# A change to a kernel

A Trainium2 kernel in Tile. Each change is traced through the code before it is run; then its result is given, and at the end why.

## The inputs

From the reference program:

~~~python
D_MODEL = 2048
BATCH = 1
SEQ = 1024
DEPTH = 1
GRID_W = 64
PLE_DIM = 256
D_ATTN = 1024
N_HEADS = 8
N_KV_HEADS = 2
HEAD_DIM = D_ATTN // N_HEADS
ROPE_THETA = 10000.0
Q_BLOCK = 128
D_SSM = 1024
SSM_GROUP = 16
N_SSM_GROUPS = D_SSM // SSM_GROUP
SSM_STATE = 64
DT_MIN = 0.001
DT_MAX = 0.1
D_MIX = D_ATTN + D_SSM
D_KV = N_KV_HEADS * HEAD_DIM
IN_SPLITS = (D_ATTN, D_KV, D_KV, D_ATTN, D_SSM, D_SSM)
D_IN = sum(IN_SPLITS)
EPS = 1e-6
kernel_name = "hybrid_gqa_axialrope_bis5_block"
~~~

The reference program's inputs, by name, type and shape:

~~~text
x: float32 [1, 1024, 2048]
p: float32 [1, 1, 1024, 256]
norm_mix: float32 [1, 2048]
w_in: float32 [1, 2048, 4608]
q_norm: float32 [1, 128]
k_norm: float32 [1, 128]
ssm_a_re: float32 [1, 2, 64, 64]
ssm_a_im: float32 [1, 2, 64, 64]
ssm_log_dt: float32 [1, 2, 64]
ssm_b_re: float32 [1, 2, 64, 64, 16]
ssm_b_im: float32 [1, 2, 64, 64, 16]
ssm_c_re: float32 [1, 2, 64, 16, 64]
ssm_c_im: float32 [1, 2, 64, 16, 64]
ssm_d: float32 [1, 1024]
w_glu: float32 [1, 1024, 2048]
b_glu: float32 [1, 2048]
w_out: float32 [1, 2048, 2048]
norm_ple: float32 [1, 2048]
w_ple_gate: float32 [1, 2048, 2048]
w_ple_proj: float32 [1, 256, 2048]
norm_final: float32 [2048]
~~~

## The kernel

This version passes the check below. Parts that the changes do not touch are left out, as marked.

~~~python
import math
from contextlib import ExitStack
import concourse.bass as bass
import concourse.tile as tile
from concourse import mybir
from concourse.masks import make_identity
from concourse._compat import with_exitstack
F32 = mybir.dt.float32
F32R = mybir.dt.float32r
I32 = mybir.dt.int32
ALU = mybir.AluOpType
AF = mybir.ActivationFunctionType
AX = mybir.AxisListType
SEQ = 1024
DM = 2048
KD = 16
HD = 128
NH = 8
NKV = 2
REP = NH // NKV
NG = 64
T = 8
C = 128
EPS = 1e-6
MAGIC = 12582912.0
LN2_HI = 0.693145751953125
LN2_LO = math.log(2.0) - LN2_HI
PI1 = 3.140625
PI2 = 0.0009670257568359375
PI3 = math.pi - PI1 - PI2
NPRM = 57
P_ER, P_EI, P_WR, P_WI, P_WN, P_RC, P_RS, P_CR, P_CI, P_RHO = 0, 8, 16, 24, 32, 40, 47, 54, 55, 56
def ssm_params(nc, pool, are, aim, ldt, sgn, prm):
    v = nc.gpsimd
    count = [0]
    def new():
        count[0] += 1
        return pool.tile([128, NG], F32, name=f"sp{count[0]}", tag="sp", bufs=40)
    def tt(a, b, op, out=None):
        out = new() if out is None else out
        v.tensor_tensor(out, a, b, op)
        return out
    def mul(a, b, out=None):
        return tt(a, b, ALU.mult, out)
    def ts(a, s1, op0, s2=None, op1=None, out=None):
        out = new() if out is None else out
        if s2 is None:
            v.tensor_scalar(out, a, s1, None, op0)
        else:
            v.tensor_scalar(out, a, s1, s2, op0, op1)
        return out
    def stt(a, s, b, op0, op1, out=None):
        return tt(ts(a, s, op0), b, op1, out)
    def rnd(a):
        return ts(ts(a, MAGIC, ALU.add), -MAGIC, ALU.add)
    def horner(x, coefs):
        acc = ts(x, coefs[-1], ALU.mult)
        for c in coefs[-2::-1]:
            acc = stt(acc, c, x, ALU.add, ALU.mult)
        return acc
    def pow2(n):
        t = ts(n, 127.0, ALU.add, 8388608.0, ALU.mult)
        i = pool.tile([128, NG], I32, name=f"spi{count[0]}", tag="spi", bufs=3)
        v.tensor_copy(i, t)
        return i.bitcast(F32)
    def exp_parts(x):
        n = rnd(ts(x, 1.0 / math.log(2.0), ALU.mult))
        r = stt(n, -LN2_HI, x, ALU.mult, ALU.add)
        r = stt(n, -LN2_LO, r, ALU.mult, ALU.add)
        p = horner(r, [1.0 / math.factorial(k) for k in range(1, 9)])
        n1 = ts(n, -126.0, ALU.max, 127.0, ALU.min)
        n2 = ts(tt(n, n1, ALU.subtract), -126.0, ALU.max, 127.0, ALU.min)
        return p, pow2(n1), pow2(n2)
    def cmul(a, b):
        re = tt(mul(a[0], b[0]), mul(a[1], b[1]), ALU.subtract)
        im = tt(mul(a[0], b[1]), mul(a[1], b[0]), ALU.add)
        return re, im
    x = ts(ldt, -250.0, ALU.max, 150.0, ALU.min)
    yield
    p, f1, f2 = exp_parts(x)
    yield
    dt = mul(stt(p, 1.0, f1, ALU.add, ALU.mult), f2)
    lre = ts(are, -1e-4, ALU.min)
    xa = ts(mul(lre, dt), -250.0, ALU.max)
    yield
    p, f1, f2 = exp_parts(xa)
    yield
    f = mul(f1, f2)
    em1 = tt(mul(f, p), ts(f, -1.0, ALU.add), ALU.add)
    rho = ts(em1, 1.0, ALU.add)
    yield
    th = mul(aim, dt)
    k = rnd(ts(th, 1.0 / math.pi, ALU.mult))
    r = stt(k, -PI1, th, ALU.mult, ALU.add)
    r = stt(k, -PI2, r, ALU.mult, ALU.add)
    r = stt(k, -PI3, r, ALU.mult, ALU.add)
    yield
    half = ts(k, 0.5, ALU.mult)
    d = tt(half, rnd(half), ALU.subtract)
    sg1 = stt(d, -8.0, d, ALU.mult, ALU.mult)
    sg = ts(sg1, 1.0, ALU.add)
    yield
    w = mul(r, r)
    q = horner(w, [(-1.0) ** j / math.factorial(2 * j + 1) for j in range(1, 7)])
    sn = mul(stt(q, 1.0, r, ALU.add, ALU.mult), sg)
    yield
    cm = horner(w, [(-1.0) ** j / math.factorial(2 * j) for j in range(1, 8)])
    cm1 = tt(mul(cm, sg), sg1, ALU.add)
    cs = ts(cm1, 1.0, ALU.add)
    yield
    l1 = tt(mul(em1, cs), cm1, ALU.add)
    li = mul(rho, sn)
    lr = mul(rho, cs)
    den = tt(mul(lre, lre), mul(aim, aim), ALU.add)
    rden = new()
    nc.vector.reciprocal(rden, den)
    yield
    def col(j):
        return prm[:, :, j]
    mul(tt(mul(l1, lre), mul(li, aim), ALU.add), rden, col(P_CR))
    mul(tt(mul(li, lre), mul(l1, aim), ALU.subtract), rden, col(P_CI))
    yield
    rho2 = mul(rho, rho)
    rho4 = mul(rho2, rho2)
    mul(rho4, rho4, col(P_RHO))
    ph = (cs, sn)
    for _ in range(3):
        ph = cmul(ph, ph)
        yield
    conj = (ph[0], ts(ph[1], -1.0, ALU.mult))
    rot = (ph[0], ts(ph[1], sgn, ALU.mult))
    for j in range(7):
        yield
        v.tensor_copy(col(P_RC + j), rot[0])
        v.tensor_copy(col(P_RS + j), rot[1])
        if j < 6:
            rot = cmul(rot, rot)
    lam = (lr, li)
    one = new()
    v.memset(one, 1.0)
    zero = new()
    v.memset(zero, 0.0)
    e = (one, zero)
    fw, bw = slice(0, 64), slice(64, 128)
    for n in range(T + 1):
        yield
        if n < T:
            for part, t in ((fw, T - 1 - n), (bw, n)):
                v.tensor_copy(prm[part, :, P_WR + t], e[0][part])
                v.tensor_copy(prm[part, :, P_WI + t], e[1][part])
                ts(e[1][part], -1.0, ALU.mult, out=prm[part, :, P_WN + t])
        if n > 0:
            g = cmul(e, conj)
            yield
            for part, t in ((fw, T - n), (bw, n - 1)):
                v.tensor_copy(prm[part, :, P_ER + t], g[0][part])
                v.tensor_copy(prm[part, :, P_EI + t], g[1][part])
        if n < T:
            e = cmul(e, lam) if n else lam
class Kernel:
    NBIG = 33
    BUFS = {
        "W": 2, "tab": 1, "E": 1, "WT": 1, "r1": 1, "r2": 1, "vr": 1, "z": 1,
        "tz": 2, "tq": 1, "ta": 1, "tb": 1, "tc": 1,
    }
    XRAW = ("tz", "tz", "tq", "ta", "tb", "tc")
    CYCLE = ("W", "W", "tab", "E", "WT", "r1", "r2", "vr", "z")
    W_DMA, W_SPLIT = 4, 2
    SSM_PERIOD = 13
    def __init__(self, ctx, tc, ins, out):
        self.tc, self.nc, self.ctx = tc, tc.nc, ctx
        self.i, self.out = ins, out
        def pool(name, **kw):
            return ctx.enter_context(tc.tile_pool(name=name, **kw))
        self.const = pool("const", bufs=1)
        self.big = pool("big", bufs=self.NBIG)
        self.wp = pool("wp", bufs=4)
        self.sm = pool("sm", bufs=1)
        self.ps = pool("ps", bufs=1, space=bass.MemoryType.PSUM)
        self.dr = pool("dr", bufs=1, space=bass.MemoryType.DRAM)
        self.ncyc = 0
        self.bgs = []
    def bg(self, gen):
        self.bgs.append(gen)
    def tick(self):
        for g in list(self.bgs):
            try:
                next(g)
            except StopIteration:
                self.bgs.remove(g)
    def drain(self):
        while self.bgs:
            self.tick()
    def b4(self, name, shape=(128, SEQ), dt=F32):
        return self.big.tile(list(shape), dt, name=name, tag="big")
    def t2k(self, tag, shape=(128, 512), dt=F32):
        pool = self.sm if tag in self.XRAW else self.sp
        return pool.tile(list(shape), dt, name=tag, tag=tag, bufs=self.BUFS[tag])
    def cyc(self, tags=CYCLE):
        self.ncyc += 1
        return self.t2k(tags[(self.ncyc - 1) % len(tags)])
    def psA(self, name):
        return self.ps.tile([128, SEQ], F32, name=name, tag="A", bufs=2)
    def psC(self, name, shape=(128, 512)):
        return self.ps.tile(list(shape), F32, name=name, tag="C", bufs=4)
    @staticmethod
    def half(h):
        return slice(512 * h, 512 * h + 512)
    def split(self, H, L, src, scale=None):
        nc = self.nc
        if scale is None:
            nc.scalar.copy(H, src)
            nc.vector.tensor_tensor(L, src, H.bitcast(F32), ALU.subtract)
        else:
            nc.scalar.activation(H, src, AF.Copy, scale=scale)
            nc.vector.scalar_tensor_tensor(L, src, scale, H.bitcast(F32), ALU.mult, ALU.subtract)
    def rsqrt(self, ss, n, width, out):
        nc = self.nc
        v, r, t = (self.t2k(tag)[:, :width] for tag in ("ta", "tb", "tc"))
        nc.vector.tensor_scalar(v, ss, 1.0 / n, EPS, ALU.mult, ALU.add)
        nc.scalar.activation(r, v, AF.Sqrt)
        nc.vector.reciprocal(r, r)
        nc.vector.tensor_tensor(t, r, r, ALU.mult)
        nc.vector.tensor_tensor(t, t, v, ALU.mult)
        nc.vector.tensor_scalar(t, t, -0.5, 1.5, ALU.mult, ALU.add)
        nc.vector.tensor_tensor(out, r, t, ALU.mult)
    def w_plan(self):
        q = []
        def tile_(w, nk):
            q.extend((w[:, 128 * j : 128 * min(j + 4, nk)], min(4, nk - j)) for j in range(0, nk, 4))
        w_in = self.i["w_in"]
        first = self.order[:2]
        for j in range(4):
            for kind, n in first:
                q.append((w_in[self.COL[kind] + n, :, self.half(j)], 4))
        for kind, n in self.order[2:]:
            tile_(w_in[self.COL[kind] + n], KD)
        for _ in range(2):
# ... lines 239 to 249 left out
    def w_dma(self):
        src, k = self.wq[len(self.w_raw)]
        raw = self.wp.tile([128, 512], F32, name="wraw", tag="wraw", bufs=3)
        self.nc.sync.dma_start(raw[:, : k * 128], src)
        self.w_raw.append(raw)
    def w_split(self):
        n = len(self.w_hl)
        k = self.wq[n][1]
        H = self.wp.tile([128, 4, 128], F32R, name="wH", tag="wH", bufs=4)
        L = self.wp.tile([128, 4, 128], F32R, name="wL", tag="wL", bufs=4)
        self.split(H[:, :k], L[:, :k], self.w_raw[n].rearrange("p (k m) -> p k m", m=128)[:, :k])
        self.w_raw[n] = None
        self.w_hl.append((H, L))
    def w_next(self):
        n = self.wi
        while len(self.w_raw) < min(n + self.W_DMA + 1, len(self.wq)):
            while len(self.w_hl) < len(self.w_raw) - 2:
                self.w_split()
            self.w_dma()
        while len(self.w_hl) < min(n + self.W_SPLIT + 1, len(self.wq)):
            self.w_split()
        self.wi += 1
        r = self.w_hl[n]
        self.w_hl[n] = None
        return r
    def consts(self):
        nc, c = self.nc, self.const
        self.vec = c.tile([128, 80], F32, name="vec")
        nc.sync.dma_start(self.vec, self.i["vec"])
        self.g_mix = self.vec[:, 0:16]
        self.g_ple = self.vec[:, 16:32]
        self.g_fin = self.vec[:, 32:48]
        self.b_glu = self.vec[:, 48:64]
        self.g_q = self.vec[:, 64:65]
        self.g_k = self.vec[:, 65:66]
        self.ident = c.tile([128, 128], F32, name="ident")
        make_identity(nc, self.ident)
        self.ones = c.tile([128, 128], F32, name="ones")
        nc.gpsimd.memset(self.ones, 1.0)
        self.mask = c.tile([128, C], F32, name="mask")
        nc.gpsimd.memset(self.mask, 1.0)
        nc.gpsimd.memset(self.mask[0:64, 0:1], 0.0)
        nc.gpsimd.memset(self.mask[64:128, C - 1 : C], 0.0)
        self.dT = c.tile([64, NG], F32, name="dT")
        self.rope_t = c.tile([128, 2, 64], F32, name="rope_t")
        self.Bm = []
        for j in range(2):
            t = c.tile([128, 2, 2, 48], F32, name=f"Bm{j}")
            nc.gpsimd.memset(t, 0.0)
            self.Bm.append(t)
        self.rq = c.tile([128, NH * T], F32, name="rq")
        self.rqs = c.tile([128, NH * T], F32, name="rqs")
        self.xsq = c.tile([128, SEQ], F32, name="xsq")
    def scratch(self):
        def d(name, shape=(128, SEQ)):
            return self.dr.tile(list(shape), F32, name=name)
        self.d_u = [d(f"d_u{n}", (T, 128, C)) for n in range(8)]
        self.d_y = [d(f"d_y{n}", (T, 128, C)) for n in range(8)]
        self.d_ga = [d(f"d_ga{n}") for n in range(8)]
        self.d_gs = [d(f"d_gs{n}") for n in range(8)]
        self.d_q = [d(f"d_q{n}") for n in range(NH)]
        self.d_k = [d(f"d_k{n}") for n in range(NKV)]
        self.d_v = [d(f"d_v{n}") for n in range(NKV)]
        self.d_o = [d(f"d_o{n}") for n in range(NH)]
        self.d_h = [[d(f"d_h{f}_{n}", (128, 512)) for n in range(KD)] for f in range(2)]
        self.d_prm = d("d_prm", (128, NG, NPRM))
    def x_dma(self, k):
        if k >= KD:
            return
        for h in range(2):
            xt = self.xp.tile([128, 512], F32, name="xraw", tag="xraw", bufs=10)
            self.nc.sync.dma_start(xt, self.i["xT"][k][:, self.half(h)])
            self.xraw.append(xt)
    def x_split(self, k):
        nc = self.nc
        H = self.b4(f"hH{k}", dt=F32R)
        L = self.b4(f"hL{k}", dt=F32R)
        self.hH.append(H)
        self.hL.append(L)
        for h in range(2):
            s = self.half(h)
            xt = self.xraw.pop(0)
            self.split(H[:, s], L[:, s], xt, self.g_mix[:, k : k + 1])
            if k == 0:
                nc.scalar.activation(self.xsq[:, s], xt, AF.Square)
            else:
                sq = self.xp.tile([128, 512], F32, name="xq", tag="xq", bufs=4)
                eng = nc.vector if h else nc.gpsimd
                if h:
                    nc.scalar.activation(sq, xt, AF.Square)
                else:
                    nc.gpsimd.tensor_tensor(sq, xt, xt, ALU.mult)
                eng.tensor_tensor(self.xsq[:, s], self.xsq[:, s], sq, ALU.add)
    def x_rstd(self):
        nc = self.nc
        pcs = [self.psC("xss") for _ in range(2)]
        for h in range(2):
            nc.tensor.matmul(pcs[h], self.ones, self.xsq[:, self.half(h)], start=True, stop=True)
        for h in range(2):
            self.rsqrt(pcs[h], DM, 512, self.xsq[:, self.half(h)])
        self.rstd = self.xsq
    def mm_k(self, ps, w, kk, k):
        nc = self.nc
        H, L = w
        rH, rL = self.hH[k], self.hL[k]
        for h in range(2):
            s = self.half(h)
            nc.tensor.matmul(ps[h], H[:, kk, :], rH[:, s], start=(k == 0), stop=False)
            nc.tensor.matmul(ps[h], H[:, kk, :], rL[:, s], start=False, stop=False)
        for h in range(2):
            nc.tensor.matmul(ps[h], L[:, kk, :], rH[:, self.half(h)], start=False, stop=(k == KD - 1))
    def psA2(self, name):
        t = self.psA(name)
        return [t[:, 0:512], t[:, 512:1024]]
    def inproj(self, kind, n, ps=None):
        ps = self.psA2(f"z{kind}{n}") if ps is None else ps
        for k in range(KD):
            if k % 4 == 0:
                w = self.w_next()
            self.mm_k(ps, w, k % 4, k)
            self.tick()
        self.bg(getattr(self, "fin_" + kind)(n, ps))
    def evac(self, ps, h):
        z = self.t2k("tz")
        self.nc.vector.tensor_tensor(z, ps[h], self.rstd[:, self.half(h)], ALU.mult)
        return z, self.half(h)
    def fin_u(self, j, ps):
        for h in range(2):
            z, s = self.evac(ps, h)
            yield
            self.nc.sync.dma_start(
                self.d_u[j][4 * h : 4 * h + 4].rearrange("t f c -> f t c"), z.rearrange("p (t c) -> p t c", t=4)
            )
    def fin_gate(self, dst, ps):
        for h in range(2):
            z, s = self.evac(ps, h)
            self.nc.scalar.activation(z, z, AF.Silu)
            yield
            yield
            self.nc.sync.dma_start(dst[:, s], z)
    def fin_ga(self, j, ps):
        return self.fin_gate(self.d_ga[j], ps)
    def fin_gs(self, j, ps):
        return self.fin_gate(self.d_gs[j], ps)
    def fin_v(self, j, ps):
        nc = self.nc
        for h in range(2):
            z, s = self.evac(ps, h)
            yield
            pc = self.psC("vtr")
            for b in range(4):
                nc.tensor.transpose(pc[:, 128 * b : 128 * b + 128], z[:, 128 * b : 128 * b + 128], self.ident)
            o = self.t2k("tq")
            nc.scalar.copy(o, pc)
            yield
            nc.sync.dma_start(self.d_v[j][:, s], o)
    def rope_ap(self, which, p, h):
        n = p.stop - p.start
        if p.start < 64:
            return self.rope_t[p, which, 0:16][:, None, :, None].to_broadcast((n, 4, 16, 8))
        a = self.rope_t[p, which, 32 * h : 32 * h + 32].rearrange("p (t j) -> p t j", t=4)
        return a[:, :, None, :].to_broadcast((n, 4, 16, 8))
    def rope(self, z, g, dst, h):
        nc = self.nc
        def v4(a):
            return a.rearrange("p (t b j) -> p t b j", t=4, j=8)
        nc.vector.tensor_scalar(z, z, g, None, ALU.mult)
        t2 = self.t2k("ta")
        for a in range(4):
            b = a ^ 1
            nc.sync.dma_start(t2[32 * b : 32 * b + 32], z[32 * a : 32 * a + 32])
        yield
        yield
        yield
        for p in (slice(0, 64), slice(64, 128)):
            nc.vector.tensor_tensor(v4(t2[p]), v4(t2[p]), self.rope_ap(1, p, h), ALU.mult)
        for p in (slice(0, 64), slice(64, 128)):
            nc.vector.tensor_tensor(v4(z[p]), v4(z[p]), self.rope_ap(0, p, h), ALU.mult)
        nc.vector.tensor_tensor(z, z, t2, ALU.add)
        yield
        yield
        nc.sync.dma_start(dst, z)
    def fin_q(self, j, ps):
        nc = self.nc
        for h in range(2):
            z, s = self.evac(ps, h)
            sq = self.t2k("tq")
            nc.scalar.activation(sq, z, AF.Square)
            yield
            yield
            pc = self.psC("qss")
            for b in range(4):
                nc.tensor.matmul(
                    pc[:, b : b + 1], sq[:, 128 * b : 128 * b + 128], self.ones[:, 0:1], start=True, stop=True
                )
            nc.vector.tensor_copy(self.rq[:, T * j + 4 * h : T * j + 4 * h + 4], pc[:, 0:4])
            yield from self.rope(z, self.g_q, self.d_q[j][:, s], h)
        if j == NH - 1:
            self.rsqrt(self.rq, HD, NH * T, self.rqs)
            nc.vector.tensor_scalar(self.rqs, self.rqs, HD ** -0.5, None, ALU.mult)
            nc.vector.tensor_scalar(self.rq, self.rqs, -1.0, None, ALU.mult)
    def fin_k(self, j, ps):
        nc = self.nc
        for h in range(2):
            z, s = self.evac(ps, h)
            sq = self.t2k("tq")
            nc.scalar.activation(sq, z, AF.Square)
            yield
            yield
            pc = self.psC("kss")
            nc.tensor.matmul(pc, self.ones, sq, start=True, stop=True)
            self.rsqrt(pc, HD, 512, sq)
            nc.vector.tensor_tensor(z, z, sq, ALU.mult)
            yield
            yield from self.rope(z, self.g_k, self.d_k[j][:, s], h)
    def params(self, pool):
        nc = self.nc
        src = {}
        for k in ("a_re", "a_im", "ldt"):
            src[k] = pool.tile([128, NG], F32, name=k)
            nc.sync.dma_start(src[k], self.i[k])
        nc.sync.dma_start(self.dT[32:48], self.i["dT"])
        nc.sync.dma_start(self.rope_t, self.i["rope"])
        sgn = pool.tile([128, 1], F32, name="sgn")
        nc.gpsimd.memset(sgn[0:64], 1.0)
        nc.gpsimd.memset(sgn[64:128], -1.0)
        prm = pool.tile([128, NG, NPRM], F32, name="prm")
        yield from ssm_params(nc, pool, src["a_re"], src["a_im"], src["ldt"], sgn, prm)
        nc.sync.dma_start(self.d_prm, prm)
    def ssm_load(self, b):
        sm, nc = self.sp, self.nc
        pb = sm.tile([128, 2, NPRM], F32, name="pb", tag="pb", bufs=2)
        nc.sync.dma_start(pb, self.d_prm[:, 2 * b : 2 * b + 2, :])
        bc = sm.tile([128, 2, 4, 16], F32, name="bc", tag="bc", bufs=2)
        nc.sync.dma_start(bc, self.i["bc"][:, 2 * b : 2 * b + 2])
        return pb, bc
    def ssm_outer(self, dst, xr, xi, pb, cols):
        gp, sm = self.nc.gpsimd, self.sp
        sh = (128, 2, T, 16)
        m1 = sm.tile([128, 2, T, 16], F32, name="m1", tag="p1", bufs=1)
        m2 = sm.tile([128, 2, T, 16], F32, name="m2", tag="p2", bufs=1)
        def wide(a):
            return a[:, :, None, :].to_broadcast(sh)
        def pw(j):
            return pb[:, :, j : j + T][:, :, :, None].to_broadcast(sh)
        for ri, (ja, jb, op) in enumerate(cols):
            gp.tensor_tensor(m1, wide(xr), pw(ja), ALU.mult)
            gp.tensor_tensor(m2, wide(xi), pw(jb), ALU.mult)
            gp.tensor_tensor(dst[:, ri].rearrange("p g (t h) -> p g t h", t=T), m1, m2, op)
    def ssm_E(self, b, pb, bc):
        sm, gp = self.sp, self.nc.gpsimd
        m1 = sm.tile([128, 2, 16], F32, name="m1", tag="p1", bufs=1)
        m2 = sm.tile([128, 2, 16], F32, name="m2", tag="p2", bufs=1)
        bb = sm.tile([128, 2, 2, 16], F32, name="bb", tag="bb", bufs=1)
        cr, ci = (pb[:, :, j : j + 1].to_broadcast((128, 2, 16)) for j in (P_CR, P_CI))
        for ri, (x, y, op) in enumerate(((cr, ci, ALU.subtract), (ci, cr, ALU.add))):
            gp.tensor_tensor(m1, bc[:, :, 0], x, ALU.mult)
            gp.tensor_tensor(m2, bc[:, :, 1], y, ALU.mult)
# ... lines 508 to 511 left out
        E = self.t2k("E", (128, 2, 2, 128))
        self.ssm_outer(E, bb[:, 0], bb[:, 1], pb, ((P_ER, P_EI, ALU.subtract), (P_EI, P_ER, ALU.add)))
        return E
    def ssm_W(self, b, pb, bc):
        sm, gp = self.sp, self.nc.gpsimd
        W = self.t2k("W", (128, 2, 2, 128))
        self.ssm_outer(W, bc[:, :, 2], bc[:, :, 3], pb, ((P_WR, P_WI, ALU.subtract), (P_WN, P_WR, ALU.subtract)))
        dd = sm.tile([64, 2, 16], F32, name="dd", tag="dd", bufs=1)
        gp.tensor_tensor(
            dd[32:48],
            self.ident[32:48, 32:48][:, None, :].to_broadcast((16, 2, 16)),
            self.dT[32:48, 2 * b : 2 * b + 2][:, :, None].to_broadcast((16, 2, 16)),
            ALU.mult,
        )
        tab = self.t2k("tab", (128, 2, 2, C))
        gp.memset(tab[:, 0, :, 0:1], 1.0)
        gp.memset(tab[:, 1, :, 0:1], 0.0)
        t1 = sm.tile([128, 2, 2, C // 2], F32, name="tb1", tag="p1", bufs=1)
        t2 = sm.tile([128, 2, 2, C // 2], F32, name="tb2", tag="p2", bufs=1)
        for j in range(7):
# ... lines 532 to 534 left out
            rs = pb[:, :, P_RS + j][:, None, :, None].to_broadcast(sh)
            a, c_, s_ = tab[:, :, :, 0:n], t1[:, :, :, 0:n], t2[:, :, :, 0:n]
            gp.tensor_tensor(c_, a, rc, ALU.mult)
            gp.tensor_tensor(s_, a, rs, ALU.mult)
            gp.tensor_tensor(tab[:, 0, :, n : 2 * n], c_[:, 0], s_[:, 1], ALU.subtract)
            gp.tensor_tensor(tab[:, 1, :, n : 2 * n], c_[:, 1], s_[:, 0], ALU.add)
        d0 = sm.tile([128, 2, C], F32, name="d0", tag="d0", bufs=1)
# ... lines 542 to 549 left out
    def ssm_WT(self, E):
        nc = self.nc
        tr = self.psC("etr", (128, 2, 2, 128))
        for ri in range(2):
            for g in range(2):
                nc.tensor.transpose(tr[:, ri, g, :], E[:, ri, g, :], self.ident)
        WT = self.t2k("WT", (128, 2, 2, 128))
        nc.scalar.copy(WT, tr)
        return WT
    def ssm_U(self, b):
        U = self.sp.tile([128, 2, C], F32, name="U", tag="U", bufs=2)
        j, g0 = b // 4, (b % 4) * 32
        for g in range(2):
            self.nc.sync.dma_start(U[:, g, :], self.d_u[j][:, g0 + 16 * g : g0 + 16 * g + 16, :])
        return U
    def ssm(self):
        nc, sm = self.nc, self.sp
        sh = (128, 2, 2 * C)
        nb = NG // 2
        ld = [self.ssm_load(0), self.ssm_load(1)]
        yield
        E = self.ssm_E(0, *ld[0])
        Wn = self.ssm_W(0, *ld[0])
        U = self.ssm_U(0)
        for _ in range(6):
            yield
        WT = self.ssm_WT(E)
        for _ in range(6):
            yield
        def f(a):
            return a.rearrange("p g c -> p (g c)")
        for b in range(nb):
# ... lines 582 to 584 left out
            V = self.psC("V", sh)
            for g in range(2):
                for ri in range(2):
                    nc.tensor.matmul(V[:, ri, C * g : C * g + C], WT[:, ri, g, :], U[:, g, :], start=True, stop=True)
            kp = self.psC("kp", (128, 2, T, 16))
            for g in range(2):
                for ri in range(2):
                    nc.tensor.matmul(kp[0:48, g], Bm[:, ri, g, :], W[:, ri, g, :], start=(ri == 0), stop=(ri == 1))
            cs = f(tab[:, 0])[:, None, :].to_broadcast(sh)
            sn = f(tab[:, 1])[:, None, :].to_broadcast(sh)
            t1, t2, vr, z = (self.t2k(tag, sh) for tag in ("r1", "r2", "vr", "z"))
            nc.vector.tensor_tensor(t1, V, cs, ALU.mult)
            nc.vector.tensor_tensor(t2, V, sn, ALU.mult)
            nc.vector.tensor_tensor(vr[:, 0], t1[:, 0], t2[:, 1], ALU.add)
            nc.vector.tensor_tensor(vr[:, 1], t1[:, 1], t2[:, 0], ALU.subtract)
            df = f(d0)
            N = 2 * C
            for r in range(2):
                nc.vector.tensor_tensor_scan(
                    z[0:64, r, 1:N], df[0:64, 0 : N - 1], vr[0:64, r, 0 : N - 1], 0.0, op0=ALU.mult, op1=ALU.add
                )
                nc.vector.tensor_tensor_scan(
                    z[64:128, r, 0 : N - 1][:, ::-1],
                    df[64:128, 1:N][:, ::-1],
                    vr[64:128, r, 1:N][:, ::-1],
                    0.0,
                    op0=ALU.mult,
# ... lines 612 to 616 left out
            k0 = sm.tile([16, 2, 16], F32, name="k0", tag="k0", bufs=1)
            nc.vector.tensor_tensor(k0, kp[32:48, :, 0, :], dd[32:48], ALU.add)
            ks = sm.tile([48, 2, T, 16], F32, name="ks", tag="ks", bufs=1)
# ... lines 620 to 622 left out
            if b + 1 < nb:
                E = self.ssm_E(b + 1, *ld[(b + 1) % 2])
            u1, u2 = self.t2k("r1", sh), self.t2k("r2", sh)
            nc.vector.tensor_tensor(u1, z, cs, ALU.mult)
            nc.vector.tensor_tensor(u2, z, sn, ALU.mult)
            S = self.t2k("vr", sh)
# ... lines 629 to 635 left out
            kd = self.dr.tile([16, 2, 240], F32, name="kd", tag="kd", bufs=3)
            nc.sync.dma_start(kd[:, :, 0:128], ks[0:16].rearrange("p g t h -> p g (t h)"))
            nc.sync.dma_start(kd[:, :, 128:240], ks[32:48, :, 1:T, :].rearrange("p g t h -> p g (t h)"))
            if b + 1 < nb:
                Un = self.ssm_U(b + 1)
# ... lines 641 to 643 left out
            M = sm.tile([128, 2, 128], F32, name="M", tag="M", bufs=1)
            for g in range(2):
                src = kd[:, g, :]
                nc.sync.dma_start(M[:, g, :], bass.AP(kd.tensor, src.offset, [[16, T], [480, 16], [1, 128]]))
            left -= 1
            yield
            if b + 1 < nb:
                WT = self.ssm_WT(E)
            left -= 1
            yield
            left -= 1
            yield
            Y = self.psC("Y", (128, 2, C))
            for g in range(2):
                nc.tensor.matmul(Y[:, g], M[:, g, :], U[:, g, :], start=True, stop=False)
                for ri in range(2):
                    nc.tensor.matmul(
                        Y[:, g], W[:, ri, g, :], S[:, ri, C * g : C * g + C], start=False, stop=(ri == 1)
                    )
            ys = sm.tile([128, 2, C], F32, name="ys", tag="ys", bufs=2)
            nc.scalar.copy(ys, Y)
            left -= 1
            yield
            j, g0 = b // 4, (b % 4) * 32
            for g in range(2):
                nc.sync.dma_start(self.d_y[j][:, g0 + 16 * g : g0 + 16 * g + 16, :], ys[:, g, :])
            if b + 2 < nb:
                ld[b % 2] = self.ssm_load(b + 2)
            if b + 1 < nb:
                U = Un
            while left > 0:
                left -= 1
                yield
    def load_split(self, name, src):
        H, L = self.b4(name + "H", dt=F32R), self.b4(name + "L", dt=F32R)
        raws = []
        for h in range(2):
            raw = self.cyc()
            self.nc.sync.dma_start(raw, src[:, self.half(h)])
            raws.append(raw)
        for h in range(2):
            yield
            self.split(H[:, self.half(h)], L[:, self.half(h)], raws[h])
        self.att[name] = (H, L)
    def load_ga(self, h):
        ga = self.b4(f"ga{h}")
        self.nc.sync.dma_start(ga, self.d_ga[h])
        self.att[f"ga{h}"] = ga
    def attn_scores(self, b):
        nc, sm = self.nc, self.sp
        h, t = b // T, b % T
        qH, qL = self.att[f"q{h}"]
        kH, kL = self.att[f"k{h // REP}"]
        S = self.psA(f"S{h}_{t}")
        qs = slice(C * t, C * t + C)
        for n in range(2):
            s = self.half(n)
            nc.tensor.matmul(S[:, s], qH[:, qs], kH[:, s], start=True, stop=False)
            nc.tensor.matmul(S[:, s], qH[:, qs], kL[:, s], start=False, stop=False)
        for n in range(2):
            s = self.half(n)
            nc.tensor.matmul(S[:, s], qL[:, qs], kH[:, s], start=False, stop=True)
        col = T * h + t
        mx = sm.tile([128, 4], F32, name="mx", tag="mx", bufs=6)
        return S, mx, col
    def attn_max(self, S, mx, col):
        nc = self.nc
        nc.vector.reduce_max(mx[:, 0:1], S, axis=AX.X)
        nc.vector.tensor_tensor(mx[:, 1:2], mx[:, 0:1], self.rq[:, col : col + 1], ALU.mult)
    def attn_exp(self, S, mx, col):
        P = self.b4(f"P{col}")
        self.nc.scalar.activation(
            P, S, AF.Exp, bias=mx[:, 1:2], scale=self.rqs[:, col : col + 1], accum_out=mx[:, 2:3]
        )
        return P, mx
    def attn_norm(self, P, mx):
        nc = self.nc
        nc.scalar.activation(P[:, 512:1024], P[:, 512:1024], AF.Copy, scale=mx[:, 3:4])
        nc.vector.tensor_scalar(P[:, 0:512], P[:, 0:512], mx[:, 3:4], None, ALU.mult)
    def attn_tr(self, P, PT, bi):
        nc = self.nc
        for hf in range(2):
            pc = self.psC("ptr", (128, 4, 128))
            for b in range(4):
                nc.tensor.transpose(pc[:, b], P[:, 512 * hf + 128 * b : 512 * hf + 128 * b + 128], self.ident)
            H, L = PT[hf]
            o = slice(128 * bi, 128 * bi + 128)
            nc.scalar.copy(H[:, :, o], pc)
            nc.vector.tensor_tensor(L[:, :, o], pc, H[:, :, o].bitcast(F32), ALU.subtract)
    def attn_pv(self, o, PT, h, hf):
        nc = self.nc
        vH, vL = self.att[f"v{h // REP}"]
        H, L = PT[hf]
        for k in range(4):
            kt = 4 * hf + k
            ks = slice(128 * kt, 128 * kt + 128)
            nc.tensor.matmul(o, vH[:, ks], H[:, k], start=(kt == 0), stop=False)
            nc.tensor.matmul(o, vH[:, ks], L[:, k], start=False, stop=False)
            nc.tensor.matmul(o, vL[:, ks], H[:, k], start=False, stop=(kt == 7))
    def attn_first(self):
        yield from self.load_split("k0", self.d_k[0])
        yield from self.load_split("q0", self.d_q[0])
        yield from self.load_split("v0", self.d_v[0])
        self.load_ga(0)
    def attn_next(self, h):
        if h % REP == 0:
            yield from self.load_split(f"k{h // REP}", self.d_k[h // REP])
            yield from self.load_split(f"v{h // REP}", self.d_v[h // REP])
        yield from self.load_split(f"q{h}", self.d_q[h])
        self.load_ga(h)
    def attention(self):
        nc = self.nc
        NB = NH * T
        P, PT = {}, {}
        for b in range(NB + 4):
# ... lines 759 to 778 left out
            if b < NB:
                P[b] = self.attn_exp(*st)
            else:
                yield b - NB
            c = b - 4
            if c >= 0:
                h, pr = c // T, (c % T) // 2
                if c % 2 == 0:
                    self.o_ps = self.psC("pv", (128, 256))
                self.attn_pv(self.o_ps, PT[c // 2], h, c % 2)
                if c % 2 == 1:
                    del PT[c // 2]
                    ga = self.att[f"ga{h}"]
                    s = slice(256 * pr, 256 * pr + 256)
                    nc.vector.tensor_tensor(ga[:, s], self.o_ps, ga[:, s], ALU.mult)
                    if pr == 3:
                        nc.sync.dma_start(self.d_o[h], ga)
            self.tick()
    def hl(self, name):
        return self.b4(name, (128, 2, 512), F32R)
    def mm_half(self, ps, nk, xs):
        nc = self.nc
        for k in range(nk):
            if k % 4 == 0:
                H, L = self.w_next()
# ... lines 804 to 806 left out
            x = xs[k]
            nc.tensor.matmul(ps, H[:, k % 4], x[:, 0], start=(k == 0), stop=False)
            nc.tensor.matmul(ps, H[:, k % 4], x[:, 1], start=False, stop=False)
            nc.tensor.matmul(ps, L[:, k % 4], x[:, 0], start=False, stop=(k == nk - 1))
            if k % 2:
                self.tick()
    def rstd_half(self, acc, out):
        pc = self.psC("hss")
        self.nc.tensor.matmul(pc, self.ones, acc, start=True, stop=True)
        self.rsqrt(pc, DM, 512, out)
    def y_load(self, hf):
        raw = []
        for j in range(8):
            t = self.cyc()
            self.nc.sync.dma_start(
                t.rearrange("p (t c) -> p t c", t=4),
                self.d_y[j][4 - 4 * hf : 8 - 4 * hf].rearrange("t f c -> f t c"),
            )
            raw.append(t)
        return raw
    def y_gelu(self, raw):
        for t in raw:
            self.nc.scalar.activation(t, t, AF.Gelu_apprx_tanh)
    def y_split(self, hf, raw, yg):
        for j in range(8):
            x = self.hl(f"yg{hf}_{j}")
            v = x.rearrange("p r (t c) -> p r t c", t=4)
            self.split(v[:, 0], v[:, 1], raw[j].rearrange("p (t c) -> p t c", t=4)[:, ::-1, :])
            yg[j] = x
            yield
    def o_load(self, hf, mix, js=range(8)):
        for j in js:
            t = self.cyc()
            self.nc.sync.dma_start(t, self.d_o[j][:, self.half(hf)])
            yield
            yield
            x = self.hl(f"ma{hf}_{j}")
            self.split(x[:, 0], x[:, 1], t)
            mix[j] = x
    def fin_glu(self, hf, n, pv, pg, gs, mix):
        nc = self.nc
        sg = self.t2k("tz")
        nc.scalar.activation(sg, pg, AF.Sigmoid, bias=self.b_glu[:, n + 8 : n + 9])
        nc.vector.scalar_tensor_tensor(sg, pv, self.b_glu[:, n : n + 1], sg, ALU.add, ALU.mult)
        nc.vector.tensor_tensor(sg, sg, gs, ALU.mult)
        yield
        x = self.hl(f"ms{hf}_{n}")
        self.split(x[:, 0], x[:, 1], sg)
        mix[8 + n] = x
    def fin_h(self, hf, n, ph, xr, hg):
# ... lines 857 to 862 left out
        if n == 0:
            nc.scalar.activation(acc, xr, AF.Square)
        else:
            s2 = self.t2k("tz")
            nc.scalar.activation(s2, xr, AF.Square)
            nc.gpsimd.tensor_tensor(acc, acc, s2, ALU.add)
        yield
        nc.sync.dma_start(self.d_h[hf][n], xr)
    def fin_g(self, hf, n, pg, pp, ho, hp):
        nc = self.nc
        acc = self.xsq[:, 512:1024]
        t = self.t2k("tz")
        nc.vector.tensor_tensor(t, pg, self.xsq[:, 0:512], ALU.mult)
        nc.scalar.activation(t, t, AF.Sigmoid)
# ... lines 877 to 885 left out
    def finish(self, hf, hs):
        nc = self.nc
        acc = self.xsq[:, 512:1024]
        self.rstd_half(acc, acc)
        for n in range(16):
            o = self.t2k("tz" if hf == 0 else "tz")
            nc.vector.scalar_tensor_tensor(o, hs[n], self.g_fin[:, n : n + 1], acc, ALU.mult, ALU.mult)
            nc.sync.dma_start(self.out[n][:, self.half(hf)], o)
            yield
    def p_load(self, hf, pT):
        for k in range(2):
            t = self.cyc()
            self.nc.sync.dma_start(t, self.i["pT"][k][:, self.half(hf)])
            yield
            x = self.hl(f"pt{hf}_{k}")
            self.split(x[:, 0], x[:, 1], t)
            pT[k] = x
# ... lines 903 to 943 left out
    COL = {"q": 0, "k": 8, "v": 10, "ga": 12, "u": 20, "gs": 28}
# ... lines 945 to 951 left out
    def run(self):
# ... lines 953 to 957 left out
        xpool = self.tc.tile_pool(name="xp", bufs=1)
# ... lines 959 to 977 left out
        prm_pool = self.tc.tile_pool(name="prm", bufs=1)
# ... lines 979 to 994 left out
        for i, (kind, j) in enumerate(self.order[3:]):
            if i == 5:
                assert params not in self.bgs
                prm_pool.__exit__(None, None, None)
                self.sp = self.ctx.enter_context(self.tc.tile_pool(name="ssm", bufs=1))
# ... lines 1000 to 1023 left out
def kernel_body(ctx: ExitStack, tc: tile.TileContext, ins: dict, out: bass.AP):
    with tc.manual_schedule():
        Kernel(ctx, tc, ins, out).run()
# ... lines 1027 to 1029 left out
    def tok(m):
        d = m.shape[-1]
        return m.reshape(C, T, d).transpose(2, 1, 0).reshape(d // 128, 128, SEQ)
    def w(m):
        k, n = m.shape
        return m.reshape(k // 128, 128, n // 128, 128).transpose(2, 1, 0, 3).reshape(n // 128, 128, k)
    def vec(v):
        return v.reshape(-1, 128).T
    def st(m):
        return m.transpose(0, 2, 1).reshape(128, NG)
# ... lines 1040 to 1076 left out
def unlayout(o):
    import numpy as np
    return np.ascontiguousarray(o.reshape(DM, T, C).transpose(2, 1, 0).reshape(1, SEQ, DM))
_INS = ["xT", "pT", "w_in", "w_glu", "w_out", "w_gate", "w_proj", "vec", "dT", "a_re", "a_im", "ldt", "bc", "rope"]
def kernel(**inputs):
# ... lines 1082 to 1088 left out
    for name in _INS:
        arr = laid[name]
        arrays[f"in_{name}_dram"] = arr
        aps[name] = nc.dram_tensor(
            f"in_{name}_dram", arr.shape, _mybir.dt.from_np(arr.dtype), kind="ExternalInput"
        ).ap()
    out = nc.dram_tensor("out_0_dram", (KD, 128, SEQ), _mybir.dt.float32, kind="ExternalOutput").ap()
# ... lines 1096 to 1100 left out
~~~

## The check

Each version is built for the chip and then run in the instruction-level simulator with its race detector on. The run must end, and the outputs must be finite and agree with the reference within bounds. A version can fail by a data race, a semaphore race, a deadlock, NaN or inf, wrong values, a read of memory that it has not written, or a refusal by the build. The simulator fills memory that was never written with NaN and refuses most reads of bytes that still belong to an earlier tile. Tile gives a tile its slot at its first write; tiles of one tag take their slots in the order in which the code first writes them, while other ready work may be reordered; a deadlock over slots is found when the kernel is built.

## Change 1, to the kernel above

~~~diff
--- before.py
+++ after.py
@@ -31,7 +31,7 @@
 NPRM = 57
 P_ER, P_EI, P_WR, P_WI, P_WN, P_RC, P_RS, P_CR, P_CI, P_RHO = 0, 8, 16, 24, 32, 40, 47, 54, 55, 56
 def ssm_params(nc, pool, are, aim, ldt, sgn, prm):
-    v = nc.gpsimd
+    v = nc.vector
     count = [0]
     def new():
         count[0] += 1
@@ -50,13 +50,17 @@
             v.tensor_scalar(out, a, s1, s2, op0, op1)
         return out
     def stt(a, s, b, op0, op1, out=None):
-        return tt(ts(a, s, op0), b, op1, out)
+        out = new() if out is None else out
+        v.scalar_tensor_tensor(out, a, s, b, op0, op1)
+        return out
     def rnd(a):
         return ts(ts(a, MAGIC, ALU.add), -MAGIC, ALU.add)
     def horner(x, coefs):
         acc = ts(x, coefs[-1], ALU.mult)
-        for c in coefs[-2::-1]:
+        for n, c in enumerate(coefs[-2::-1]):
             acc = stt(acc, c, x, ALU.add, ALU.mult)
+            if n % 3 == 2:
+                yield
         return acc
     def pow2(n):
         t = ts(n, 127.0, ALU.add, 8388608.0, ALU.mult)
@@ -67,7 +71,7 @@
         n = rnd(ts(x, 1.0 / math.log(2.0), ALU.mult))
         r = stt(n, -LN2_HI, x, ALU.mult, ALU.add)
         r = stt(n, -LN2_LO, r, ALU.mult, ALU.add)
-        p = horner(r, [1.0 / math.factorial(k) for k in range(1, 9)])
+        p = yield from horner(r, [1.0 / math.factorial(k) for k in range(1, 9)])
         n1 = ts(n, -126.0, ALU.max, 127.0, ALU.min)
         n2 = ts(tt(n, n1, ALU.subtract), -126.0, ALU.max, 127.0, ALU.min)
         return p, pow2(n1), pow2(n2)
@@ -77,13 +81,13 @@
         return re, im
     x = ts(ldt, -250.0, ALU.max, 150.0, ALU.min)
     yield
-    p, f1, f2 = exp_parts(x)
+    p, f1, f2 = yield from exp_parts(x)
     yield
     dt = mul(stt(p, 1.0, f1, ALU.add, ALU.mult), f2)
     lre = ts(are, -1e-4, ALU.min)
     xa = ts(mul(lre, dt), -250.0, ALU.max)
     yield
-    p, f1, f2 = exp_parts(xa)
+    p, f1, f2 = yield from exp_parts(xa)
     yield
     f = mul(f1, f2)
     em1 = tt(mul(f, p), ts(f, -1.0, ALU.add), ALU.add)
@@ -101,10 +105,10 @@
     sg = ts(sg1, 1.0, ALU.add)
     yield
     w = mul(r, r)
-    q = horner(w, [(-1.0) ** j / math.factorial(2 * j + 1) for j in range(1, 7)])
+    q = yield from horner(w, [(-1.0) ** j / math.factorial(2 * j + 1) for j in range(1, 7)])
     sn = mul(stt(q, 1.0, r, ALU.add, ALU.mult), sg)
     yield
-    cm = horner(w, [(-1.0) ** j / math.factorial(2 * j) for j in range(1, 8)])
+    cm = yield from horner(w, [(-1.0) ** j / math.factorial(2 * j) for j in range(1, 8)])
     cm1 = tt(mul(cm, sg), sg1, ALU.add)
     cs = ts(cm1, 1.0, ALU.add)
     yield
@@ -123,6 +127,7 @@
     rho2 = mul(rho, rho)
     rho4 = mul(rho2, rho2)
     mul(rho4, rho4, col(P_RHO))
+    v = nc.gpsimd
     ph = (cs, sn)
     for _ in range(3):
         ph = cmul(ph, ph)
@@ -161,9 +166,9 @@
     NBIG = 33
     BUFS = {
         "W": 2, "tab": 1, "E": 1, "WT": 1, "r1": 1, "r2": 1, "vr": 1, "z": 1,
-        "tz": 2, "tq": 1, "ta": 1, "tb": 1, "tc": 1,
+        "tz": 2, "tq": 2, "zz": 1, "t4": 1,
     }
-    XRAW = ("tz", "tz", "tq", "ta", "tb", "tc")
+    XRAW = ("tz", "tq", "zz", "t4")
     CYCLE = ("W", "W", "tab", "E", "WT", "r1", "r2", "vr", "z")
     W_DMA, W_SPLIT = 4, 2
     SSM_PERIOD = 13
@@ -216,7 +221,9 @@
             nc.vector.scalar_tensor_tensor(L, src, scale, H.bitcast(F32), ALU.mult, ALU.subtract)
     def rsqrt(self, ss, n, width, out):
         nc = self.nc
-        v, r, t = (self.t2k(tag)[:, :width] for tag in ("ta", "tb", "tc"))
+        vr = self.t2k("t4", (128, 2, 512))
+        v, r = vr[:, 0, :width], vr[:, 1, :width]
+        t = self.t2k("tq")[:, :width]
         nc.vector.tensor_scalar(v, ss, 1.0 / n, EPS, ALU.mult, ALU.add)
         nc.scalar.activation(r, v, AF.Sqrt)
         nc.vector.reciprocal(r, r)
@@ -299,6 +306,7 @@
             self.Bm.append(t)
         self.rq = c.tile([128, NH * T], F32, name="rq")
         self.rqs = c.tile([128, NH * T], F32, name="rqs")
+        self.rk = c.tile([128, T], F32, name="rk")
         self.xsq = c.tile([128, SEQ], F32, name="xsq")
     def scratch(self):
         def d(name, shape=(128, SEQ)):
@@ -409,59 +417,73 @@
             return self.rope_t[p, which, 0:16][:, None, :, None].to_broadcast((n, 4, 16, 8))
         a = self.rope_t[p, which, 32 * h : 32 * h + 32].rearrange("p (t j) -> p t j", t=4)
         return a[:, :, None, :].to_broadcast((n, 4, 16, 8))
-    def rope(self, z, g, dst, h):
+    def rope(self, z, g, dst):
         nc = self.nc
         def v4(a):
             return a.rearrange("p (t b j) -> p t b j", t=4, j=8)
         nc.vector.tensor_scalar(z, z, g, None, ALU.mult)
-        t2 = self.t2k("ta")
+        yield
+        yield
+        t2 = self.t2k("t4", (128, SEQ))
         for a in range(4):
             b = a ^ 1
             nc.sync.dma_start(t2[32 * b : 32 * b + 32], z[32 * a : 32 * a + 32])
-        yield
-        yield
-        yield
-        for p in (slice(0, 64), slice(64, 128)):
-            nc.vector.tensor_tensor(v4(t2[p]), v4(t2[p]), self.rope_ap(1, p, h), ALU.mult)
-        for p in (slice(0, 64), slice(64, 128)):
-            nc.vector.tensor_tensor(v4(z[p]), v4(z[p]), self.rope_ap(0, p, h), ALU.mult)
-        nc.vector.tensor_tensor(z, z, t2, ALU.add)
+        for _ in range(4):
+            yield
+        for h in range(2):
+            s = self.half(h)
+            for p in (slice(0, 64), slice(64, 128)):
+                nc.vector.tensor_tensor(v4(t2[p, s]), v4(t2[p, s]), self.rope_ap(1, p, h), ALU.mult)
+                nc.vector.tensor_tensor(v4(z[p, s]), v4(z[p, s]), self.rope_ap(0, p, h), ALU.mult)
+                yield
+            nc.vector.tensor_tensor(z[:, s], z[:, s], t2[:, s], ALU.add)
         yield
         yield
         nc.sync.dma_start(dst, z)
+    def sumsq(self, ps):
+        nc = self.nc
+        z = self.t2k("zz", (128, SEQ))
+        sqs = []
+        for h in range(2):
+            s = self.half(h)
+            nc.vector.tensor_tensor(z[:, s], ps[h], self.rstd[:, s], ALU.mult)
+            sq = self.t2k("tq")
+            nc.scalar.activation(sq, z[:, s], AF.Square)
+            sqs.append(sq)
+        yield
+        yield
+        yield
+        pc = self.psC("qss")
+        for t in range(T):
+            sq = sqs[t // 4][:, 128 * (t % 4) : 128 * (t % 4) + 128]
+            nc.tensor.matmul(pc[:, t : t + 1], sq, self.ones[:, 0:1], start=True, stop=True)
+        return z, pc
     def fin_q(self, j, ps):
         nc = self.nc
-        for h in range(2):
-            z, s = self.evac(ps, h)
-            sq = self.t2k("tq")
-            nc.scalar.activation(sq, z, AF.Square)
-            yield
-            yield
-            pc = self.psC("qss")
-            for b in range(4):
-                nc.tensor.matmul(
-                    pc[:, b : b + 1], sq[:, 128 * b : 128 * b + 128], self.ones[:, 0:1], start=True, stop=True
-                )
-            nc.vector.tensor_copy(self.rq[:, T * j + 4 * h : T * j + 4 * h + 4], pc[:, 0:4])
-            yield from self.rope(z, self.g_q, self.d_q[j][:, s], h)
+        z, pc = yield from self.sumsq(ps)
+        nc.vector.tensor_copy(self.rq[:, T * j : T * j + T], pc[:, 0:T])
+        yield from self.rope(z, self.g_q, self.d_q[j])
         if j == NH - 1:
             self.rsqrt(self.rq, HD, NH * T, self.rqs)
             nc.vector.tensor_scalar(self.rqs, self.rqs, HD ** -0.5, None, ALU.mult)
             nc.vector.tensor_scalar(self.rq, self.rqs, -1.0, None, ALU.mult)
     def fin_k(self, j, ps):
         nc = self.nc
-        for h in range(2):
-            z, s = self.evac(ps, h)
-            sq = self.t2k("tq")
-            nc.scalar.activation(sq, z, AF.Square)
-            yield
-            yield
-            pc = self.psC("kss")
-            nc.tensor.matmul(pc, self.ones, sq, start=True, stop=True)
-            self.rsqrt(pc, HD, 512, sq)
-            nc.vector.tensor_tensor(z, z, sq, ALU.mult)
-            yield
-            yield from self.rope(z, self.g_k, self.d_k[j][:, s], h)
+        z, pc = yield from self.sumsq(ps)
+        nc.vector.tensor_copy(self.rk, pc[:, 0:T])
+        self.rsqrt(self.rk, HD, T, self.rk)
+        for h in range(2):
+            dg = self.t2k("tq", (128, 4, 128))
+            for b in range(4):
+                t = 4 * h + b
+                nc.vector.tensor_scalar(dg[:, b], self.ident, self.rk[:, t : t + 1], None, ALU.mult)
+            yield
+            yield
+            pc = self.psC("kbc")
+            nc.tensor.matmul(pc, self.ones, dg.rearrange("p b c -> p (b c)"), start=True, stop=True)
+            nc.vector.tensor_tensor(z[:, self.half(h)], pc, z[:, self.half(h)], ALU.mult)
+            yield
+        yield from self.rope(z, self.g_k, self.d_k[j])
     def params(self, pool):
         nc = self.nc
         src = {}
@@ -660,7 +682,7 @@
                     nc.tensor.matmul(
                         Y[:, g], W[:, ri, g, :], S[:, ri, C * g : C * g + C], start=False, stop=(ri == 1)
                     )
-            ys = sm.tile([128, 2, C], F32, name="ys", tag="ys", bufs=2)
+            ys = sm.tile([128, 2, C], F32, name="ys", tag="ys", bufs=1)
             nc.scalar.copy(ys, Y)
             left -= 1
             yield
~~~

### Trace

1. Hunks in order.
- `ssm_params`: `v = nc.vector`; `stt` becomes one `scalar_tensor_tensor`; `horner` and `exp_parts` become generators; `v = nc.gpsimd` again before `ph`. Tags `sp` (40), `spi` (3).
- `BUFS`/`XRAW`: `ta`, `tb`, `tc` go; `tq` 2 slots, `zz` 1, `t4` 1, all in pool `sm`.
- `rsqrt`: `v`, `r` are two halves of one `t4` tile; `t` comes from `tq`.
- `consts`: new `rk` [128, 8].
- `rope`: full width [128, 1024], `t2` from `t4`, more yields.
- New `sumsq`: `z` in `zz`, two `tq` tiles, one `psC` tile with 8 single-column matmuls.
- `fin_q`, `fin_k` use `sumsq`; `fin_k` scales keys through `dg` (`tq`) and `psC("kbc")`.
- `ssm`: `ys` goes to `bufs=1`.

2. Engine switch. Does `v = nc.gpsimd` reach the helpers? `v` is a local of `ssm_params` and the nested functions read it at call time, so `cmul` and the copies after that line run on GpSimd. The returned values come back through `yield from`. Every vector operand is a [128, 64] SBUF tile starting at partition 0, with immediate scalars. The vector `tensor_copy(i, t)` to int32 converts (n+127)·2^23 with n+127 ≤ 254, an exact fp32 integer under 2^31. `rnd` is still two instructions with an fp32 tile between them. The fused `stt` computes `(a op0 s) op1 b`, which is the old order of operations.

3. Slots of `sp`. The fused `stt` allocates one tile instead of two, so live ranges shrink. `lre` lives from its write to `mul(li, lre)`. Tile releases a slot after the tile's last reader, so 40 slots limit the number live at once, and that number is no larger than before.

4. Does `params` finish in time for `assert params not in self.bgs`? Added yields: `exp_parts` has 8 coefficients, 7 loop trips, yields at n=2 and 5, so 2 each and 4 for both calls. Sine has 6 coefficients, 5 trips, 1 yield. Cosine has 7, 6 trips, 2 yields. That is 7 more. Old count: 11 before the `ph` loop, 3, 7, then 9+8=17, which totals 38. New count: 45 yields, 46 ticks. Five `inproj` calls of 16 ticks precede `i == 5`, 80 ticks, provided `params` starts by that loop. Its start is in left-out lines of `run`. The margin is at least 34 ticks.

5. Space. Old `sm`: tz 2×2 + tq 2 + ta, tb, tc 6 = 12 KiB. New: tz 4 + tq 4 + zz 4 + t4 4 = 16 KiB, +4096 B. `ys` is 2×128×4 = 1024 B per slot, −1024 B in `sp`. `rk` adds 32 B or its padding. Net about +3 KiB. Partial total in the ssm phase: big 33×4096 = 135168; wp 3×2048+8×2048 = 22528; sm 16384; const about 7.5 KiB (xsq 4096, Bm 1536, ident, ones, mask, rope_t 2048, the rest about 1100, so closer to 8800 B). `sp`: nine 2 KiB slots 18432; p1, p2 2048; U 2048; M, d0, ys, ks 4096; pb 912+, bc 1024, bb 256, dd 128, k0 128, mx 96+: about 29200. Sum: 135168+22528+16384+8800+29200 = 212080 B. The Trainium skill, "SBUF — State Buffer", gives about 208 KiB usable, 212992 B. About 900 B remain before padding, the builder's exact limit and any tiles in the left-out lines. This cannot be closed exactly; it is the tightest point. The `xp` phase (28 KiB `xp`, about 26 KiB `prm`) depends on left-out lifetimes.

6. Tick count of a finisher against the 16 ticks of `inproj`. `fin_q`: `sumsq` 3 yields, `rope` 2+4+4+2 = 12, in all 15; the 16th `next` issues `dma_start(dst, z)` and ends. It fits exactly before the following `bg`. `fin_k`: 3 + 2×3 + 12 = 21 yields, so it overlaps the next finisher by 6 ticks.

7. Does that overlap deadlock on `zz` (1 slot)? If `fin_k(0)` is followed at once by `fin_k(1)` or `fin_q`, the new `z` write is emitted on VectorE at tick 17 and waits for the release of the old `z`, whose rope instructions are emitted later on VectorE, ticks 17 to 21, and its DMA at 22. Under `manual_schedule` this might be a cycle; if other ready work may pass, it resolves. `self.order` is in left-out lines, so adjacency is not established. With a `u`, `ga`, `gs` or `v` finisher next, `tz` is separate, and `fin_v` takes `tq` after `dg` has been read at ticks 6 and 9. A possible deadlock, not a shown one.

8. `tq` in `fin_k`. Allocation order: sq0, sq1, `t`, dg0, dg1. `t` needs sq0's slot, freed by matmuls t=0..3, emitted earlier. dg0 needs sq1's, freed by t=4..7. dg1 takes `t`'s, whose last read is the final multiply of `rsqrt`. No cycle. `t4`: `vr` is finished within `rsqrt` before `rope` writes `t2`; in `fin_q(7)` `t2` is last read by the add ahead of `rsqrt`. The old call with `out=sq` a `tq` tile is gone. `x_rstd` calls `rsqrt` twice in sequence on the single `t4` slot.

9. `rsqrt(self.rk, HD, T, self.rk)` in place: `ss` is read only by the first instruction, `out` written by the last. Only columns 0:8 of `v`, `r`, `t` are written and read. `rk` is written by `tensor_copy(self.rk, pc[:, 0:T])` first.

10. PSUM in `sumsq`. Eight matmuls, each `start=True, stop=True`, on columns 0..7 of one bank; each clears bits only and overwrites its own column, and nothing accumulates. `pc[m, t] = Σ_p sq[p, 128t+m]`, and only 0:8 is read. For `fin_q`, column `T*j + t` equals the old `T*j + 4*h + b`.

11. Key scaling. `dg[p, b, c] = ident[p, c]·rk[p, 4h+b]`; the ones matmul gives `pc[m, 128b+c] = rk[c, 4h+b]`, the factor for column 512h+128b+c of `z`. All four `b` are written before the read. The multiply has one PSUM input. `rk` is last read at tick 7, before any next `fin_k` writes it.

12. `rope`. Four DMAs fill all 128 partitions of `t2`. `v4(t2[p, s])` is [64, 4, 16, 8], the shape of `rope_ap`; both inputs start at the same partition. The add for half h follows both `p` trips. `dst` is the whole `d_q[j]`.

13. `ys` single slot: its readers, two DMAs, are emitted one tick after the copy, 13 ticks before the next write; the wait resolves.

14. Weighing. No printed line gives a certain fault. Possible ones, in order: SBUF space at build (sum about 900 B under the limit), then a `zz` slot cycle depending on the unseen order. The riskiest new access is `dg` built from `rk`, closed by `tensor_copy(self.rk, pc[:, 0:T])` and the index match of step 11. A pass is expected, with moderate confidence.

Verdict before the run: it passes the check (chance of passing: 60 in 100).

### Result

The version passed the check.

## Why change 1 passed

A near version deadlocked:

~~~text
DeadlockException: Deadlock detected!
Tile zz_2477 (needed by I-2481, InstTensorTensor from kernel.py::230) is waiting for a slot of tag 'zz' (without tag= or offset=, a tile's tag is its name) of pool 'sm' (bufs=1); all of that tag's slots are held by zz_2431.
Tile wraw_2543 (needed by I-2544, InstDMACopy from kernel.py::260) is waiting for a slot of tag 'wraw' (without tag= or offset=, a tile's tag is its name) of pool 'wp' (bufs=3); all of that tag's slots are held by wraw_2279, wraw_2413, wraw_2490.
[cut]
~~~

From that version to this one:

~~~diff
--- before.py
+++ after.py
@@ -224,5 +224,5 @@
         vr = self.t2k("t4", (128, 2, 512))
         v, r = vr[:, 0, :width], vr[:, 1, :width]
-        t = self.t2k("zz", (128, 2, 512))[:, 0, :width]
+        t = self.t2k("tq")[:, :width]
         nc.vector.tensor_scalar(v, ss, 1.0 / n, EPS, ALU.mult, ALU.add)
         nc.scalar.activation(r, v, AF.Sqrt)
~~~

The easiest place to break is the scratch tile `t` in `rsqrt`. `fin_k` now calls `self.rsqrt(self.rk, HD, T, self.rk)` while `z` from `sumsq` holds the single `zz` slot (`"zz": 1`).

The near version took `t = self.t2k("zz", (128, 2, 512))[:, 0, :width]`. Its first write, the `tensor_tensor(t, r, r, ALU.mult)`, needs the slot that `z` holds. `z` is released only after `dma_start(dst, z)` in `rope`, and that depends on the `kbc` multiply, `dg` and `rk`, which this same `rsqrt` writes last from `t`. That is a data cycle on every schedule. The message fits: `zz_2477`, needed by the InstTensorTensor I-2481, waits for the slot held by `zz_2431`. The diff puts `vr` on line 224, so line 230 is `tensor_tensor(t, r, r, ALU.mult)` and the waiting tile is `t`; the `zz` tile written before it in `fin_k` is `z`. The `wraw` line is likely a consequence. The cycle lies in slot allocation, so such a build gives no program for a chip.

The rule follows from the code and the message: a tile cannot share a one-slot tag with a live tile whose release depends on it.

`t = self.t2k("tq")[:, :width]` keeps this version right. `tq` has 2 slots, used in the order sq0, sq1, `t`, dg0, dg1. The two squares are released by the eight `qss` matmuls, which depend on nothing in `rsqrt`, and `t` is released by the write of `out`. The pass says nothing about the chip (not run).

The trace in hindsight. Step 8 decided it: the `tq` order and the release of sq0 by matmuls t=0..3.

Step 7 miscounts once. "`dg` has been read at ticks 6 and 9": the second `kbc` matmul follows eight yields, so tick 9, and the first follows five, so tick 6; both hold. "rope instructions ... ticks 17 to 21" is false: the rotation falls at ticks 16 to 20, the first trip at 16, the last add at 20. Step 13 is one tick high: if `SSM_PERIOD` = 13 is the length of a trip (set in left-out lines), the two DMAs come 12 ticks before the next write of `ys`, not 13.

Steps 4, 5 and 7 rested on left-out lines (`run`, `self.order`), and step 5 on a partial sum. The result settles all three: the assertion held, the space fitted, and no `zz` cycle formed between finishers.

To carry over. When a change merges scratch tags and moves a helper's temporary onto a shared tag, list at each call site which tiles of that tag are live, and check that at least one slot is released by instructions that do not depend on the helper's output and, under `manual_schedule`, are emitted before the temporary's first write.
